# A change to a kernel

A Trainium2 kernel in raw Bass. Each change is traced through the code before it is run; then its result is given, and at the end why.

## The inputs

From the reference program:

~~~python
D_MODEL = 1024
BATCH = 1
SEQ = 256
DEPTH = 2
GRID_W = 64
NA_HEADS = 8
NA_HEAD_DIM = 64
NA_WIDTH = NA_HEADS * NA_HEAD_DIM
NA_KR_MAX = 8
NA_KW = 16
HY_WIDTH = 512
HY_SHORT = 3
HY_POS_BANDS = 16
HY_POS_DIM = 1 + 2 * HY_POS_BANDS
HY_FFN_HIDDEN = 64
HY_DECAY_TARGET = 1e-2
HY_FAST_PCT = 0.3
HY_SLOW_PCT = 1.5
HY_FILTER_SCALE = 0.03
N_BRANCHES = 2
IN_WIDTH = 3 * NA_WIDTH + 3 * HY_WIDTH + N_BRANCHES * D_MODEL
PEER_HEADS = 8
PEER_NKEYS = 128
PEER_N = PEER_NKEYS * PEER_NKEYS
PEER_DKEY = 256
PEER_TOPK = 16
PEER_CHUNK = 128
EPS = 1e-6
kernel_name = "hybrid_na_hyena_peer_encoder"
_drawn_inputs = setup_inputs
def setup_inputs(seed: int = 0) -> dict:
    key = jax.random.key(seed)
    ks = iter(jax.random.split(key, 32))
    def nrm(shape, scale):
        return jax.random.normal(next(ks), shape, jnp.float32) * scale
    return {
        "x": nrm((BATCH, SEQ, D_MODEL), 1.0),
        "norm1_g": 1.0 + nrm((DEPTH, D_MODEL), 0.02),
        "w_in": nrm((DEPTH, D_MODEL, IN_WIDTH), D_MODEL ** -0.5),
        "gate_b": nrm((DEPTH, N_BRANCHES, D_MODEL), 0.02),
        "na_q_g": 1.0 + nrm((DEPTH, NA_HEAD_DIM), 0.02),
        "na_k_g": 1.0 + nrm((DEPTH, NA_HEAD_DIM), 0.02),
        "na_rpb": nrm((DEPTH, NA_HEADS, 2 * NA_KR_MAX - 1, 2 * NA_KW - 1), 0.02),
        "hy_conv_w": nrm((DEPTH, HY_SHORT, 3 * HY_WIDTH), HY_SHORT ** -0.5),
        "hy_conv_b": nrm((DEPTH, 3 * HY_WIDTH), 0.02),
        "hy_w1": nrm((DEPTH, HY_POS_DIM, HY_FFN_HIDDEN), HY_POS_DIM ** -0.5),
        "hy_b1": nrm((DEPTH, HY_FFN_HIDDEN), 0.02),
        "hy_freq": 1.0 + nrm((DEPTH, HY_FFN_HIDDEN), 0.02),
        "hy_w2": nrm((DEPTH, HY_FFN_HIDDEN, HY_FFN_HIDDEN), HY_FFN_HIDDEN ** -0.5),
        "hy_b2": nrm((DEPTH, HY_FFN_HIDDEN), 0.02),
        "hy_w3": nrm((DEPTH, HY_FFN_HIDDEN, 2 * HY_WIDTH), HY_FILTER_SCALE * HY_FFN_HIDDEN ** -0.5),
        "hy_bias": nrm((DEPTH, HY_WIDTH), 1.0),
        "w_up_na": nrm((DEPTH, NA_WIDTH, D_MODEL), NA_WIDTH ** -0.5),
        "w_up_hy": nrm((DEPTH, HY_WIDTH, D_MODEL), HY_WIDTH ** -0.5),
        "w_out": nrm((DEPTH, D_MODEL, D_MODEL), D_MODEL ** -0.5),
        "norm2_g": 1.0 + nrm((DEPTH, D_MODEL), 0.02),
        "peer_wq": nrm((DEPTH, D_MODEL, PEER_HEADS * PEER_DKEY), D_MODEL ** -0.5),
        "peer_subkeys": nrm((DEPTH, PEER_HEADS, 2, PEER_NKEYS, PEER_DKEY // 2), (PEER_DKEY // 2) ** -0.5),
        "peer_u": nrm((DEPTH, PEER_N, D_MODEL), D_MODEL ** -0.5),
        "peer_v": nrm((DEPTH, PEER_N, D_MODEL), D_MODEL ** -0.5),
    }
def setup_inputs(seed=0):
    import zlib
    import numpy as np
    out = dict(_drawn_inputs(seed))
    spreads = {}
    factors = {'gate_b': 8.0,
     'na_q_g': 8.0,
     'na_k_g': 8.0,
     'na_rpb': 8.0,
     'hy_b1': 8.0,
     'hy_freq': 8.0,
     'hy_b2': 8.0,
     'norm2_g': 8.0,
     'peer_wq': 2.918,
     'peer_subkeys': 2.918,
     'peer_u': 3.248,
     'peer_v': 2.905}
    for name, (base, spread) in spreads.items():
        noise = np.random.default_rng([zlib.crc32(name.encode()), seed]).standard_normal(out[name].shape)
        drawn = base * np.exp(spread * noise) if base else spread * noise
        out[name] = __import__('jax').numpy.asarray(drawn.astype(out[name].dtype))
    for name, factor in factors.items():
        out[name] = (out[name] * factor).astype(out[name].dtype)
    return out
~~~

## The kernel

This version passes the check below. Parts that the changes do not touch are left out, as marked.

~~~python
import math
from contextlib import ExitStack
import numpy as np
import concourse.bass as bass
from concourse import mybir
from concourse.alu_op_type import AluOpType as ALU
P = 128
D = 1024
S = 256
DEPTH = 2
GRID_W = 64
ROWS = S // GRID_W
# ... lines 13 to 21 left out
NK = 128
TOPK = 16
EPS = 1e-6
KT = D // P
TT = S // P
RING = 4
HT = D // 2
T_QK, T_V, T_HY, T_GATE = 0, 8, 12, 24
T_UP, T_OUT, T_WQ, T_U = 40, 48, 56, 72
T_VT = T_U + NK
TILES = T_VT + NK
GROUPS = TILES // RING
AHEAD = 2
SORTED = 52
ROUTED = 60
FULL, SHORT = 3, 4
CANDS = FULL * TOPK + (TOPK - FULL) * SHORT
ONES = 8
LOW_AT = 80
PACE = 233
TOK = 4
PAIRS = TOK // 2
TGROUPS = S // TOK
LATE = NK - ROUTED
C_G1, C_G2, C_GB, C_QG, C_KG, C_CW, C_CB = 0, 8, 16, 32, 33, 34, 70
N_COLS = 82
QUAD = P // 4
WARM = 20
F32 = mybir.dt.float32
BF16 = mybir.dt.bfloat16
FP16 = mybir.dt.float16
F32R = mybir.dt.float32r
U32 = mybir.dt.uint32
# ... lines 55 to 60 stand in the diff
ROUTE_BANKS = (2, 3, 5, 7)
WEIGHT_SCALE = 2.0 ** 15
MAGIC = 1.5 * 2.0 ** 23
TWO_PI_HI = 6.28125
TWO_PI_LO = 2.0 * math.pi - TWO_PI_HI
PI_BELOW = 3.1415925
class Signal:
    def __init__(self, sem, per_layer):
        self.sem, self.per_layer = sem, per_layer
    def at(self, layer, count):
        return layer * self.per_layer + count
def encoder_kernel(nc, x_in, stream, subkeys, cols, ffn_cols, w1_in, w2_in, w3_in, skip_in, rpb_in,
                   pos_in, dft_in, decay_in, spread_in, mask_in, mats_in, iota_in, out):
    ctx = ExitStack()
    with ctx:
        def sb(name, shape, dt=F32):
            return ctx.enter_context(nc.sbuf_tensor(name, shape, dt))
        def sem(name):
            return ctx.enter_context(nc.semaphore(name))
        def sig(name, per_layer):
            return Signal(sem(name), per_layer)
        arena_at = (nc.sbuf_base + 31) // 32 * 32
        arena = sb("arena", [P, NK * S])
        ring = sb("ring", [P, RING, D])
# ... lines 85 to 87 left out
        w_hi = sb("w_hi", [P, 2 * AHEAD, HT], F32R)
        w_lo = sb("w_lo", [P, 2 * AHEAD, HT], F32R)
        experts_at = (nc.sbuf_base + 31) // 32 * 32
        e_hi = sb("e_hi", [P, AHEAD, S], F32R)
        e_lo = sb("e_lo", [P, AHEAD, S], F32R)
# ... lines 93 to 108 left out
        bank = [ctx.enter_context(nc.psum_tensor(f"bank{i}", [P, 512], F32)) for i in range(8)]
# ... lines 110 to 211 left out
        hi_ready = sig("hi_ready", 2 * TILES)
        lo_ready = [sig(f"lo_ready{half}", TILES) for half in range(2)]
        tile_done = sig("tile_done", TILES)
        e_hi_ready = sig("e_hi_ready", NK)
        e_lo_ready = sig("e_lo_ready", NK)
# ... lines 217 to 221 left out
        raw_hi_ready = sig("raw_hi_ready", 2 * KT)
        raw_ready = sig("raw_ready", 2 * KT)
# ... lines 224 to 304 left out
        def _(sp):
            def load(n, slot):
                sp.dma_start(ring[:, slot, :], stream[bass.ds(n, 1), :, :].rearrange("a p n -> (a p) n")
                             ).then_inc(ring_full[slot].sem, 16)
            def refill(turn, slot):
                for half in range(2):
                    sp.wait_ge(lo_ready[half].sem, turn * RING + (slot + 1 - RING))
                load(turn * RING + slot, slot)
            def layer_loads(l):
# ... lines 314 to 326 left out
                def taps(slot):
                    if slot == 0:
                        small(taps_in, spread, spread_in)
                    elif slot == 1:
                        small(taps_in, w3, w3_in[at].rearrange("a p b n -> (a p) b n"))
                    elif slot == 3:
                        small(taps_in, skip[0:1, :], skip_in[at, :])
                        small(taps_in, decay[:, :, :], decay_in)
                for slot in range(RING):
                    refill(l * GROUPS + 1, slot)
                    taps(slot)
                for r in range(ROWS):
                    for slot in (2 * (r % 2), 2 * (r % 2) + 1):
                        refill(l * GROUPS + 2 + r // 2, slot)
                        if slot % 2 == 0:
                            offsets(r)
                small(tables_in, mask, mask_in)
                for slot in range(RING):
                    refill(l * GROUPS + 4, slot)
                    if slot % 2 == 0:
                        two = slice(slot, slot + 2)
                        small(tables_in, dft[:, two, :, :], dft_in[:, two, :, :])
                with sp.Fori(l * GROUPS + 5, (l + 1) * GROUPS) as turn:
                    for slot in range(RING):
                        refill(turn, slot)
# ... lines 352 to 370 left out
            for l in range(DEPTH):
                layer_loads(l)
                if l + 1 < DEPTH:
                    for slot in range(RING):
                        refill((l + 1) * GROUPS, slot)
            for b in range(KT // 2):
                two = slice(2 * b, 2 * b + 2)
                sp.wait_ge(x_summed.sem, x_summed.at(DEPTH - 1, b + 1))
                sp.dma_start(out[:, two, :], xT[:, two, :]).then_inc(stored, 16)
            sp.wait_ge(stored, 16 * (KT // 2))
        def low_parts(eng, l, i, tile, halves=(0, 1)):
            for half in halves:
                eng.wait_ge(hi_ready.sem, hi_ready.at(l, i * (2 * RING) + (2 * tile + half + 1)))
                part_ = 2 * (tile % AHEAD) + half
                eng.tensor_tensor(w_lo[:, part_, :], ring[:, tile % RING, half * HT:(half + 1) * HT],
                                  w_hi[:, part_, :].bitcast(F32), ALU.subtract).then_inc(lo_ready[half].sem, 1)
        @block.gpsimd
        def _(pool):
            def low_half(l, tile, half, nr):
                pool.wait_ge(hi_ready.sem, hi_ready.at(l, nr))
                part_ = 2 * (tile % AHEAD) + half
                pool.tensor_tensor(w_lo[:, part_, :], ring[:, tile % RING, half * HT:(half + 1) * HT],
                                   w_hi[:, part_, :].bitcast(F32), ALU.subtract).then_inc(lo_ready[half].sem, 1)
            def pool_layer(l):
                if l:
                    pool.wait_ge(layer_chain, l)
                for half in range(2):
                    for tile in range(AHEAD):
# ... lines 399 to 405 stand in the diff
                    pool.wait_ge(e_hi_ready.sem, e_hi_ready.at(l, i * RING + (n + 1)))
                    pool.tensor_tensor(e_lo[:, n % AHEAD, :], experts[:, bass.ds(i * RING + n, 1), :].rearrange(
                        "p a t -> p (a t)"), e_hi[:, n % AHEAD, :].bitcast(F32), ALU.subtract
                        ).then_inc(e_lo_ready.sem, 1)
                expert_low(0, 0)
                expert_low(0, 1)
                low_parts(pool, l, 0, T_VT, [1])
                low_parts(pool, l, 0, T_VT + 1, [1])
                def v_low(i, n):
                    expert_low(i, n + AHEAD)
                    low_parts(pool, l, i, T_VT + n + AHEAD, [1])
                with pool.Fori(0, NK // RING - 1) as i:
                    for s in range(RING):
                        v_low(i, s)
                for n in range(NK - RING, NK - AHEAD):
                    v_low(0, n)
            for l in range(DEPTH):
                pool_layer(l)
        @block.scalar
        def _(act):
            steps = [0]
            def high_wait(l, i, tile):
                slot = ring_full[tile % RING]
                act.wait_ge(slot.sem, slot.at(l, i * 16 + 16 * (tile // RING + 1)))
                if tile >= AHEAD:
                    act.wait_ge(tile_done.sem, tile_done.at(l, i * RING + (tile + 1 - AHEAD)))
            def high_half(tile, half):
                nc.scalar.activation(w_hi[:, 2 * (tile % AHEAD) + half, :],
                                     ring[:, tile % RING, half * HT:(half + 1) * HT], ACT.Copy
                                     ).then_inc(hi_ready.sem, 1)
# ... lines 436 to 440 left out
            def act_layer(l):
# ... lines 442 to 455 left out
                def tile_wait(tile):
                    assert n_split[0] == tile + AHEAD
# ... lines 458 to 461 left out
                def raw_high(n, k, src):
                    gain = (C_G1, C_G2)[n - 1]
                    nc.scalar.activation(raw_hi[n][:, k, :], src, ACT.Copy,
                                         scale=col[:, gain + k:gain + k + 1]).then_inc(raw_hi_ready.sem, 1)
# ... lines 466 to 476 left out
                def square_pair(b):
                    if l:
                        act.wait_ge(raw_ready.sem, raw_ready.at(l, 2 * b + 2))
# ... lines 480 to 499 left out
                def first_half(tile):
                    slot = ring_full[tile]
                    if l:
                        act.wait_ge(slot.sem, slot.at(l, 16))
# ... lines 504 to 510 left out
                def second_half(tile):
                    if not l:
                        slot = ring_full[tile]
                        act.wait_ge(slot.sem, slot.at(l, 16))
# ... lines 515 to 517 left out
                def next_halves(tile, between):
                    slot = ring_full[tile]
                    act.wait_ge(slot.sem, slot.at(l, 16))
# ... lines 521 to 688 left out
                with act.Fori(2, (T_U - T_WQ) // RING) as w:
# ... lines 690 to 697 left out
                def first_low(i, n):
                    act.wait_ge(tile_done.sem, tile_done.at(l, i * RING + (T_U + n + 1)))
# ... lines 700 to 705 left out
                def gelus(first, count):
                    with act.Fori(0, count // RING) as i:
                        for s in range(RING):
                            first_low(i, first + s)
                            high_parts(l, i, T_U + first + s + AHEAD)
                            gelu(i, first + s - 2)
                def expert_high(i, n):
                    nc.scalar.activation(e_hi[:, n % AHEAD, :], experts[:, bass.ds(i * RING + n, 1), :].rearrange(
                        "p a t -> p (a t)"), ACT.Copy).then_inc(e_hi_ready.sem, 1)
                def late_gelu(i, n, to=fresh):
                    act.wait_ge(tile_done.sem, tile_done.at(l, i * RING + (T_U + ROUTED + n + 1)))
                    nc.scalar.activation(u_lo[:, n % 2, :], bank[n % 2][:, S:2 * S], ACT.Copy
                                         ).then_inc(u_lo_ready.sem, 1)
                    high_parts(l, i, T_U + ROUTED + n + AHEAD)
# ... lines 720 to 725 left out
                for n in range(RING):
                    first_low(0, n)
                    high_parts(l, 0, T_U + n + AHEAD)
                    if n >= 2:
                        gelu(0, n - 2)
                gelus(RING, SORTED - 3 * RING)
                for n in range(SORTED - 2 * RING, SORTED - RING - 1):
                    first_low(0, n)
                    high_parts(l, 0, T_U + n + AHEAD)
                    gelu(0, n - 2)
                n = SORTED - RING - 1
                high_parts(l, 0, T_U + n + AHEAD)
# ... lines 738 to 741 left out
                n = SORTED - RING
                high_parts(l, 0, T_U + n + AHEAD)
# ... lines 744 to 747 left out
                n = SORTED - RING + 1
                high_wait(l, 0, T_U + n + AHEAD)
                high_half(T_U + n + AHEAD, 0)
                gelu(0, n - 2)
                high_half(T_U + n + AHEAD, 1)
                first_low(0, n)
                for n in range(SORTED - RING + 2, SORTED):
                    first_low(0, n)
                    high_parts(l, 0, T_U + n + AHEAD)
                    gelu(0, n - 2)
                gelus(SORTED, ROUTED - SORTED)
# ... lines 759 to 763 left out
                with act.Fori(0, TGROUPS // RING) as i:
# ... lines 765 to 780 left out
                with act.Fori(0, NK // RING - 2) as i:
# ... lines 782 to 805 left out
        def _(dve):
# ... lines 807 to 810 left out
            def dve_layer(l):
# ... lines 812 to 822 left out
                def raw_low(n, k, src):
                    gain = (C_G1, C_G2)[n - 1]
                    V.scalar_tensor_tensor(raw_lo[n][:, k, :], src, col[:, gain + k:gain + k + 1],
                                           raw_hi[n][:, k, :].bitcast(F32), ALU.mult, ALU.subtract
                                           ).then_inc(raw_ready.sem, 1)
# ... lines 828 to 869 left out
                    return V.tensor_tensor(act_lo[:, k, :], src, act_hi[:, k, :].bitcast(F32), ALU.subtract)
                def attention_parts(p):
                    dve.wait_ge(pv_done.sem, pv_done.at(l, p + 1))
                    link(V.tensor_copy(attn_hi[:, p, :], attn_ps[p]))
                    V.tensor_tensor(attn_lo[:, p, :], attn_ps[p], attn_hi[:, p, :].bitcast(F32), ALU.subtract
                                    ).then_inc(attn_ready.sem, 1)
                def sine_argument(n, b):
                    dve.wait_ge(ffn_done.sem, ffn_done.at(l, n))
                    link(V.tensor_scalar(arg, bank[5][:, 0:P], ffn_col[:, b:b + 1], ffn_col[:, 1:2],
                                         ALU.add, ALU.mult))
                    link(V.tensor_scalar(turns, arg, 1.0 / (2.0 * math.pi), MAGIC, ALU.mult, ALU.add))
                    link(V.tensor_scalar(turns, turns, MAGIC, None, ALU.subtract))
                    link(V.scalar_tensor_tensor(arg, turns, -TWO_PI_HI, arg, ALU.mult, ALU.add))
                    link(V.scalar_tensor_tensor(arg, turns, -TWO_PI_LO, arg, ALU.mult, ALU.add))
                    V.tensor_scalar(arg, arg, PI_BELOW, -PI_BELOW, ALU.min, ALU.max
                                    ).then_inc(arg_ready.sem, 1)
                def sum_copy():
                    dve.wait_ge(v_sum.sem, v_sum.at(l - 1, 1))
                    V.tensor_scalar(v_out[:, 1, :], bank[5][:, :], 1.0 / WEIGHT_SCALE, None, ALU.mult
                                    ).then_inc(sum_by_dve.sem, 1)
                def x_pair(b):
                    return xT[:, 2 * b:2 * b + 2, :].rearrange("p a t -> p (a t)")
                def add_delta(b, dst):
                    dve.wait_ge(delta_done.sem, delta_done.at(l - 1, b + 1))
# ... lines 894 to 900 stand in the diff
                    sum_copy()
                    add_delta(0, x_pair(0))
                    add_delta(1, x_pair(1))
                    dve.wait_ge(tile_done.sem, tile_done.at(l - 1, TILES))
                    for j in range(2):
                        V.tensor_scalar(v_out[:, 3, j * S:(j + 1) * S], bank[7][:, j * S:(j + 1) * S],
                                        1.0 / WEIGHT_SCALE, None, ALU.mult).then_inc(sum_by_dve.sem, 1)
                    add_delta(2, x_pair(2))
                    add_delta(3, x_pair(3))
                    return
                pair_sum = norm_tmp[:, 0:2, :].rearrange("p a t -> p (a t)")
                if l:
                    sum_copy()
                for b0 in (0, 2):
                    for b in (b0, b0 + 1):
                        if l:
                            add_delta(b, delta[b][:, :])
                    for b in (b0, b0 + 1):
                        raw_low_pair(b)
                for b in range(KT // 2):
                    add_squares(b, pair_sum, bank[6 + b % 2][:, :])
                    if l:
                        V.tensor_copy(x_pair(b), delta[b][:, :]).then_inc(x_kept.sem, 1)
# ... lines 924 to 1050 left out
                def real_products(f):
                    for part_ in range(2):
                        ins = V.tensor_tensor(prod[:, f, part_, :], bank[4 + f][:, :], spectrum[:, part_, f, :],
# ... lines 1054 to 1086 left out
                def merged_low(m):
                    dve.wait_ge(merged_hi_ready.sem, merged_hi_ready.at(l, m + 1))
                    hi, lo = (act_hi, act_lo) if m < 4 else (merged_hi, merged_lo)
                    V.tensor_tensor(lo[:, m % 4, :], bank[m % 4][:, S:2 * S], hi[:, m % 4, :].bitcast(F32),
# ... lines 1091 to 1150 left out
                with dve.Fori(2, (T_U - T_WQ) // RING) as w:
# ... lines 1152 to 1166 left out
                before_exp = SORTED - RING
# ... lines 1168 to 1216 left out
                                             iota_ps.unsqueeze(1).to_broadcast(shape3), ALU.is_equal))
                        worked(232, before_exp)
                        pick4 = pick[:, :, :].rearrange("p (h k) a -> p h k a", h=PH)
                        link(V.tensor_tensor(pick4, pick4,
                                             index_ps[:, :, side, :].unsqueeze(2).to_broadcast(wide), ALU.mult))
                        worked(232, before_exp)
                        link(V.tensor_reduce(slots[:, tt, side, :], pick[:, :, :], AX, ALU.add))
                        worked(232, before_exp)
                best_v = best_all[:, :, :].rearrange("p t (h k) -> p (t h) k", k=TOPK)
                expd_v = expd[:, :, :].rearrange("p t (h k) -> p (t h) k", k=TOPK)
                shape = [P, TT * PH, TOPK]
                V.tensor_tensor(expd_v, best_v, best_v[:, :, 0:1].to_broadcast(shape), ALU.subtract
                                ).then_inc(best_ready.sem, 1)
                while summed[0] < before_exp + 1:
                    sum_first()
                pending[0] = 0
                dve.wait_ge(expd_ready.sem, expd_ready.at(l, 1))
                den = top_if[:, :, :, :].rearrange("p a b c -> p (a b c)")
                link(V.tensor_reduce(den[:, 0:16], expd_v, AX, ALU.add))
                link(V.reciprocal(den[:, 16:32], den[:, 0:16]))
                for tt in range(TT):
                    ins = V.scalar_tensor_tensor(
                        slots[:, tt, 2, :].rearrange("p (h k) -> p h k", k=TOPK),
# ... lines 1240 to 1245 stand in the diff
                    link(V.memset(experts[:, j0:j1, :], 1.0))
                    worked(27 * (j1 - j0), at_most)
                for j0 in range(ROUTED, LOW_AT, ONES):
                    ones(j0, min(j0 + ONES, LOW_AT), SORTED)
                while summed[0] < SORTED:
                    sum_first()
                pending[0] = 0
                for tt in range(TT):
                    dve.wait_ge(slotT_done.sem, slotT_done.at(l, tt + 1))
                    cols_ = slice(tt * P, (tt + 1) * P)
                    src = bank[6 + tt][:, 0:3 * P].rearrange("p (c t) -> p c t", c=3)
                    rest = bank[6 + tt][:, 3 * P:4 * P]
                    link(V.tensor_copy(slotT[:, 0:3, cols_], src))
                    link(V.tensor_tensor(rest, src[:, 2, :], slotT[:, 2, cols_], ALU.subtract))
                    link(V.tensor_copy(slotT[:, 3, cols_], rest))
                    worked(220, ROUTED)
                link(V.tensor_scalar(weight_ps.bitcast(U32), slotT[:, 2:2 + WEIGHT_PARTS, :].rearrange("p c t -> p (c t)").bitcast(U32),
                                     0, None, ALU.bitwise_or))
                V.drain().then_inc(route_done.sem, 1)
                worked(80, ROUTED)
                for j0 in range(LOW_AT + RING, NK, ONES):
                    ones(j0, min(j0 + ONES, NK), ROUTED)
                def one_hots(i, n):
# ... lines 1269 to 1328 left out
                with dve.Fori(0, TGROUPS // RING - 1) as i:
# ... lines 1330 to 1332 left out
                for n in range(LATE - AHEAD, LATE):
                    add_parts(0, n)
                    if n == LATE - AHEAD:
                        dve.wait_ge(lo_ready[0].sem, lo_ready[0].at(l, POOL_TILES))
                    low_parts(V, l, 0, POOL_TILES + n - (LATE - AHEAD), [0])
                    store_late(0, n, last_fresh)
                with dve.Fori(0, NK // RING - 1) as i:
                    for s in range(RING):
                        low_parts(V, l, i, T_VT + s + AHEAD, [0])
                for n in range(TILES - RING + AHEAD, TILES):
                    low_parts(V, l, 0, n, [0])
# ... lines 1344 to 1347 left out
        def _(pe):
            T = nc.tensor
            def pe_layer(l):
                def parts_ready(i, tile, half):
                    pe.wait_ge(lo_ready[half].sem, lo_ready[half].at(l, i * RING + (tile + 1)))
                def weights(part_, tile, k):
                    return part_[:, 2 * (tile % AHEAD) + k // 4, (k % 4) * P:(k % 4 + 1) * P]
                def product(out_, tile, j, k, start, stop, parts=(act_hi, act_lo)):
                    hi, lo = parts
                    T.matmul(out_, weights(w_hi, tile, j), hi[:, k, :], start=start, stop=False,
                             skip_group_check=True)
                    T.matmul(out_, weights(w_hi, tile, j), lo[:, k, :], start=False, stop=False,
                             skip_group_check=True)
                    return T.matmul(out_, weights(w_lo, tile, j), hi[:, k, :], start=False, stop=stop,
                                    skip_group_check=True)
                def raw_parts(n):
                    return raw_hi[n], raw_lo[n]
                def contract(out_, i, tile, wait=None, parts=(act_hi, act_lo)):
                    hi, lo = parts
                    for k in range(KT):
                        if k % 4 == 0:
                            pe.wait_ge(hi_ready.sem, hi_ready.at(l, i * (2 * RING) + (2 * tile + k // 4 + 1)))
                        if wait is not None:
                            wait(k)
                        for moving in (hi, lo):
                            T.matmul(out_, weights(w_hi, tile, k), moving[:, k, :], start=(k == 0 and moving is hi),
                                     stop=False, skip_group_check=True)
                    for k in range(KT):
                        if k % 4 == 0:
                            parts_ready(i, tile, k // 4)
                        ins = T.matmul(out_, weights(w_lo, tile, k), hi[:, k, :], start=False, stop=(k == KT - 1),
                                       skip_group_check=True)
                    return ins
                def wide_tile(out_, i, tile, both, wait=None):
                    for k in range(KT):
                        if k % 4 == 0:
                            parts_ready(i, tile, k // 4)
                        if wait is not None:
                            wait(k)
                        T.matmul(out_[:, 0:2 * S], weights(w_hi, tile, k), both[:, :, k, :],
                                 start=(k == 0), stop=False, skip_group_check=True)
                        ins = T.matmul(out_[:, 0:S], weights(w_lo, tile, k), both[:, 0, k, :],
                                       start=False, stop=(k == KT - 1), skip_group_check=True)
                    ins.then_inc(tile_done.sem, 1)
                def trunk_part(n):
                    def wait(k):
                        pe.wait_ge(raw_ready.sem, raw_ready.at(l, (n - 1) * KT + k + 1))
                    return wait
                def project(tile, m, wait=None, parts=(act_hi, act_lo)):
                    if m >= 4:
                        pe.wait_ge(tile_copied.sem, tile_copied.at(l, m - 3))
                    contract(bank[m % 4][:, 0:S], 0, tile, wait=wait, parts=parts).then_inc(tile_done.sem, 1)
                def mean_square(n):
                    pe.wait_ge(sum_ready.sem, sum_ready.at(l, n))
                    if n == 1:
                        if l:
                            pe.wait_ge(x_kept.sem, x_kept.at(l - 1, 4))
                        for tt in range(TT):
                            T.matmul(v_ms_ps[:, tt:tt + 1], norm_tmp[:, 1, tt * P:(tt + 1) * P],
                                     mean_all[:, 0:1], start=True, stop=True, skip_group_check=True)
                    T.matmul(bank[4][:, 0:S], mean_all, norm_tmp[:, 1, :], start=True, stop=True,
                             skip_group_check=True).then_inc(ms_done.sem, 1)
                def head_columns(i):
                    return by_head[:, QUAD - 2 - 2 * i:2 * QUAD - 2 - 2 * i]
                def spread_scales():
                    for i in range(2):
                        for j in range(4):
                            rows = slice(j * QUAD, (j + 1) * QUAD)
                            ins = T.matmul(bank[4 + j][:, i * S:(i + 1) * S], spread[rows, i, :],
                                           qk_tmp[rows, 2, :], start=True, stop=True)
                            if i:
# ... lines 1419 to 1445 stand in the diff
                    v_last(l - 1, NK - 1, 1)
                first_tiles(0, 0)
                if l:
                    turn_sums(l - 1, 1)
                first_tiles(1, 0)
                first_tiles(0, 1)
                first_tiles(1, 1)
                def first_mean(k):
                    if k == 4:
                        pe.wait_ge(mats_loaded, 16)
                        mean_square(1)
                for m in range(AHEAD, 8):
                    if m < 4 and l:
                        pe.wait_ge(x_kept.sem, x_kept.at(l - 1, m - 1))
                    if m == 7:
                        pe.wait_ge(net_in.sem, net_in.at(l, net_in.per_layer))
                    project(T_QK + m, m, first_mean if m == 3 else None, raw_parts(1))
                pe.wait_ge(v_scale_ready.sem, v_scale_ready.at(l, 1))
                for e in range(TT):
                    ins = T.matmul(bank[5][e * FFN:(e + 1) * FFN, 0:P], w1[0:POS, :], pos[0:POS, e, :],
                                   start=True, stop=True)
                ins.then_inc(ffn_done.sem, 1)
                for n in range(4):
                    if n == 1:
                        pe.wait_ge(tile_copied.sem, tile_copied.at(l, 8))
                        for i in range(2):
                            for j in range(4):
                                ins = T.matmul(bank[4][j * QUAD:(j + 1) * QUAD, 0:S], head_columns(i),
# ... lines 1474 to 1477 left out
                    for half in range(2):
                        parts_ready(0, T_V + n, half)
                        k, part_ = 2 * n + half, 2 * (n % AHEAD) + half
                        for tt in range(TT):
                            tokens = slice(tt * P, (tt + 1) * P)
                            T.matmul(bank[6 + tt][:, :], raw_hi[1][:, k, tokens], w_hi[:, part_, :],
                                     start=(k == 0), stop=False)
                            T.matmul(bank[6 + tt][:, :], raw_hi[1][:, k, tokens], w_lo[:, part_, :],
                                     start=False, stop=False)
                            ins = T.matmul(bank[6 + tt][:, :], raw_lo[1][:, k, tokens], w_hi[:, part_, :],
                                           start=False, stop=(k == KT - 1))
                    ins.then_inc(tile_done.sem, 1)
                    if n == 3:
                        pe.wait_ge(arg_ready.sem, arg_ready.at(l, 1))
                        pe.wait_ge(sin_done.sem, sin_done.at(l, 1))
                        for e in range(TT):
                            rows = slice(e * FFN, (e + 1) * FFN)
                            ins = T.matmul(bank[5][rows, 0:P], w2[rows, :], h1[rows, :], start=True, stop=True)
# ... lines 1496 to 1508 left out
                for n in range(4):
                    sd, e = n // TT, n % TT
                    rows = slice(e * FFN, (e + 1) * FFN)
                    T.matmul(bank[4 + n][:, :], h2[rows, :], w3_sd[rows, sd, :], start=True, stop=True
# ... lines 1513 to 1517 left out
                for n in range(4):
# ... lines 1519 to 1521 left out
                    ins = T.matmul(bank[4 + n][:, :], dft[:, ri, e, 0:P], filters[:, ri, e, :], start=True, stop=True)
                    ins.then_inc(spec_done.sem, 1)
                def head_pair(p):
                    if p:
                        pe.wait_ge(scores_ready.sem, scores_ready.at(l, 2 * p))
                    for qt in range(TT):
                        for j in range(2):
                            rows = slice(j * HD, (j + 1) * HD)
                            ins = T.matmul(bank[4 + j][:, qt * S:(qt + 1) * S], qk_n[rows, p, qt * P:(qt + 1) * P],
# ... lines 1531 to 1540 left out
                def turn_mixed():
                    pe.wait_ge(z_ready.sem, z_ready.at(l, 1))
                    pe.wait_ge(scores_ready.sem, scores_ready.at(l, NH))
                    for tt in range(TT):
                        for ct in range(4):
                            ins = T.transpose(bank[4 + tt][:, ct * P:(ct + 1) * P],
# ... lines 1547 to 1549 left out
                def mixed_spectrum(ri, e):
                    T.matmul(bank[4 + 2 * ri + e][:, :], dft[:, ri, e, 0:P], z_tok[:, e, :], start=True, stop=True
                             ).then_inc(zf_done.sem, 1)
                for h in range(NH):
# ... lines 1554 to 1557 left out
                    for qt in range(TT):
                        for kt in range(TT):
                            ins = T.transpose(bank[6][:, kt * S + qt * P:kt * S + (qt + 1) * P],
# ... lines 1561 to 1576 left out
                    for kt in range(TT):
                        for j in range(2):
                            g = h - 1 + j
                            ins = T.matmul(attn_ps[h // 2][j * HD:(j + 1) * HD, :], v_tok[:, kt, g * HD:(g + 1) * HD],
                                           probs_T[:, j, kt, :], start=(kt == 0), stop=(kt == TT - 1))
                    ins.then_inc(pv_done.sem, 1)
                def up(n, wait=None):
                    for j in (0, 1):
# ... lines 1585 to 1589 left out
                        parts_ready(0, T_UP + n, j)
                        for k in range(4):
# ... lines 1592 to 1594 left out
                            ins = product(bank[m % 4][:, 0:S], T_UP + n, 4 * j + k, first + k, k == 0, k == 3,
# ... lines 1596 to 1604 left out
                for ct in range(4):
                    for e in range(TT):
                        for ri in range(2):
                            ins = T.matmul(bank[4 + ct][:, e * P:(e + 1) * P],
# ... lines 1609 to 1611 left out
                for j in (0, 1):
                    pe.wait_ge(up_used.sem, up_used.at(l, 8 + j - 3))
                    parts_ready(0, T_UP + 4, j)
                for k in range(4):
                    pe.wait_ge(hyena_ready.sem, hyena_ready.at(l, k + 1))
                    for j in (0, 1):
                        ins = product(bank[(8 + j) % 4][:, 0:S], T_UP + 4, 4 * j + k, 4 + k, k == 0, k == 3)
# ... lines 1619 to 1622 left out
                def out_product(m, k):
                    if k % 4 == 0:
                        parts_ready(0, T_OUT + m, k // 4)
                    if m == 0:
                        pe.wait_ge(up_used.sem, up_used.at(l, 8 + k + 1))
                    return product(bank[4 + m % 4][:, 0:S], T_OUT + m, k, k % 4, k == 0, k == KT - 1,
                                   (act_hi, act_lo) if k < 4 else (merged_hi, merged_lo))
                def second_out_high(k):
                    if k == 0:
                        pe.wait_ge(hi_ready.sem, hi_ready.at(l, 2 * (T_OUT + 1) + 1))
                    for moving in (act_hi, act_lo):
                        T.matmul(bank[5][:, 0:S], weights(w_hi, T_OUT + 1, k), moving[:, k, :],
                                 start=(k == 0 and moving is act_hi), stop=False, skip_group_check=True)
                def second_out_low(k):
                    if k == 0:
                        parts_ready(0, T_OUT + 1, 0)
                    T.matmul(bank[5][:, 0:S], weights(w_lo, T_OUT + 1, k), act_hi[:, k, :], start=False, stop=False,
                             skip_group_check=True)
# ... lines 1641 to 1656 left out
                with pe.Fori(1, (T_U - T_WQ) // RING) as w:
# ... lines 1658 to 1661 left out
                for n in range(8):
# ... lines 1663 to 1667 left out
                    for c in range(4):
                        m = 4 * g + c
                        ins = T.matmul(bank[4 + g][:, c * P:(c + 1) * P], q2T[:, m, tt * P:(tt + 1) * P],
                                       subk[:, m, :], start=True, stop=True)
                    ins.then_inc(score_done.sem, 1)
                def u_tile(i, s, first):
                    if first + s >= 4:
                        pe.wait_ge(gelu_done.sem, gelu_done.at(l, i * RING + (first + s - 3)))
                    wide_tile(bank[s % 4], i, T_U + first + s, both_acts)
                def late_tile(i, n):
                    pe.wait_ge(gelu_done.sem, gelu_done.at(l, i * RING + (ROUTED + n - (3 if n < AHEAD else 1))))
                    wide_tile(bank[n % 2], i, T_U + ROUTED + n, both_acts)
                def routing_weights(i, n):
                    pe.wait_ge(onehot_ready.sem, onehot_ready.at(l, i * RING + (n + 1)))
                    for t in range(TOK):
                        for c in range(WEIGHT_PARTS):
                            ins = T.matmul(bank[ROUTE_BANKS[n]][:, t * NK:(t + 1) * NK], onehot_i[:, n % BURST, t // 2, :, t % 2],
# ... lines 1685 to 1687 left out
                def v_tile(i, n):
                    first = i is None and n == 0
                    i = 0 if i is None else i
                    pe.wait_ge(e_lo_ready.sem, e_lo_ready.at(l, i * RING + (n + 1)))
                    for half in range(2):
                        parts_ready(i, T_VT + n, half)
                        if first and half:
                            pe.wait_ge(late_stored.sem, late_stored.at(l, LATE - AHEAD))
                        ins = v_half(n, half, first, False)
# ... lines 1697 to 1700 left out
                with pe.Fori(0, SORTED // RING - 1) as i:
# ... lines 1702 to 1704 left out
                for tt in range(TT):
                    for c in range(3):
                        ins = T.transpose(bank[6 + tt][:, c * P:(c + 1) * P], slots[:, tt, c, :], identity)
                    ins.then_inc(slotT_done.sem, 1)
                with pe.Fori(0, (ROUTED - SORTED) // RING) as i:
                    for s in range(RING):
                        u_tile(i, s, SORTED)
# ... lines 1712 to 1714 left out
                with pe.Fori(0, TGROUPS // RING) as i:
# ... lines 1716 to 1718 left out
                        late_tile(i, n + AHEAD)
                for n in range(LATE - AHEAD, LATE):
                    late_tile(0, n)
                pe.wait_ge(score_copied.sem, score_copied.at(l, 8))
                for n in range(RING):
                    v_tile(None, n)
                with pe.Fori(0, NK // RING - 2) as i:
                    for s in range(RING):
                        v_tile(i, RING + s)
                v_tile(None, NK - RING)
                v_last(l, NK - 3, 0)
                v_last(l, NK - 3, 1)
                v_last(l, NK - 2, 0)
                v_last(l, NK - 1, 0)
                v_last(l, NK - 2, 1)
            def v_half(n, half, first, last):
                part_ = 2 * (n % AHEAD) + half
                for tt in range(TT):
                    tokens = slice(tt * P, (tt + 1) * P)
                    for w_, e_ in ((w_hi, e_hi), (w_lo, e_hi), (w_hi, e_lo)):
                        ins = T.matmul(bank[4 + 2 * half + tt][:, :], e_[:, n % AHEAD, tokens], w_[:, part_, :],
                                       start=first and w_ is w_hi and e_ is e_hi, stop=last and e_ is e_lo,
                                       skip_group_check=True)
# ... lines 1742 to 1752 stand in the diff
                    ins.then_inc((half_done if n < NK - 1 else v_sum).sem, 1)
            def turn_sums(l, half):
                both = l == DEPTH - 1
                pe.wait_ge(sum_by_act.sem, sum_by_act.at(l, 1 + (half if both else 2 * half)))
                pe.wait_ge(sum_by_dve.sem, sum_by_dve.at(l, 1 + (half if both else 0)))
                for ct in range(4):
                    for tt in range(TT):
                        at = (ct % 2) * S + tt * P
                        ins = T.transpose(delta[2 * half + ct // 2][:, at:at + P],
                                          v_out[:, 2 * half + tt, ct * P:(ct + 1) * P], identity)
                    if ct % 2:
                        ins.then_inc(delta_done.sem, 1)
            def final_turns(l):
                for tt in range(TT):
                    for b in (2, 3):
                        if tt == 0:
                            pe.wait_ge(sum_by_act.sem, sum_by_act.at(l, 2))
                        else:
                            pe.wait_ge(sum_by_dve.sem, sum_by_dve.at(l, b))
                        for j in range(2):
                            at = j * S + tt * P
                            ins = T.transpose(delta[b][:, at:at + P],
                                              v_out[:, 2 + tt, (2 * b - 4 + j) * P:(2 * b - 3 + j) * P], identity)
# ... lines 1776 to 1778 left out
            for _ in range(WARM):
                T.matmul(bank[0][:, 0:P], w_rest[:, :], w_rest[:, :], start=True, stop=True)
# ... lines 1781 to 1785 left out
def constants():
# ... lines 1787 to 1791 left out
    lo, hi = math.log(1e-2) / 1.5, math.log(1e-2) / 0.3
    deltas = np.linspace(lo, hi, HW, dtype=f32)
# ... lines 1794 to 1798 left out
    half = np.stack([np.cos(theta.T), -np.sin(theta.T)])[:, 0:P].reshape(2, P, P, TT) / S
# ... lines 1800 to 1807 left out
    for half in range(2):
# ... lines 1809 to 1831 left out
def kernel(**inputs):
# ... lines 1833 to 1854 left out
    arrays = {
        "x_in": a["x"][0].T.reshape(KT, P, S).transpose(1, 0, 2),
# ... lines 1857 to 1871 left out
    return np.ascontiguousarray(y.transpose(1, 0, 2).reshape(D, S).T[None])
~~~

## The check

Each version is built for the chip and then run in the instruction-level simulator with its race detector on. The run must end, and the outputs must be finite and agree with the reference within bounds. A version can fail by a data race, a semaphore race, a deadlock, NaN or inf, wrong values, a read of memory that it has not written, or a refusal by the build. The simulator fills memory that was never written with NaN and refuses most reads of bytes that still belong to an earlier tile.

## Change 1, to the kernel above

~~~diff
--- before.py
+++ after.py
@@ -55,6 +55,8 @@
 ACT = mybir.ActivationFunctionType
 AX = mybir.AxisListType.X
 POOL_TILES = T_VT
+EXP_TILE = T_U + SORTED - RING + 1 + AHEAD
+assert EXP_TILE % RING == RING - 1
 LOWEST = -3.0e38
 WEIGHT_PARTS = 2
 BURST = RING
@@ -399,7 +401,14 @@
                         low_half(l, tile, half, AHEAD * half + tile + 1)
                 for tile in range(AHEAD, RING):
                     low_parts(pool, l, 0, tile)
-                with pool.Fori(1, POOL_TILES // RING) as i:
+                with pool.Fori(1, EXP_TILE // RING) as i:
+                    for s in range(RING):
+                        low_parts(pool, l, i, s)
+                for tile in range(EXP_TILE // RING * RING, EXP_TILE):
+                    low_parts(pool, l, 0, tile)
+                low_parts(pool, l, 0, EXP_TILE, [1])
+                pool.wait_ge(lo_ready[0].sem, lo_ready[0].at(l, EXP_TILE + 1))
+                with pool.Fori((EXP_TILE + 1) // RING, POOL_TILES // RING) as i:
                     for s in range(RING):
                         low_parts(pool, l, i, s)
                 def expert_low(i, n):
@@ -894,7 +903,7 @@
                     V.tensor_tensor(dst, delta[b][:, :], x_pair(b), ALU.add).then_inc(x_summed.sem, 1)
                 def raw_low_pair(b):
                     for j in range(2):
-                        dve.wait_ge(raw_hi_ready.sem, raw_hi_ready.at(l, 2 * b + 2 if l else 2 * b + j + 1))
+                        dve.wait_ge(raw_hi_ready.sem, raw_hi_ready.at(l, 2 * b + j + 1))
                         src = delta[b][:, j * S:(j + 1) * S] if l else xT[:, 2 * b + j, :]
                         raw_low(1, 2 * b + j, src)
                 if l == DEPTH:
@@ -1240,6 +1249,8 @@
                         expd[:, tt, :].rearrange("p (h k) -> p h k", k=TOPK), WEIGHT_SCALE,
                         den[:, 16 + 8 * tt:24 + 8 * tt].unsqueeze(2).to_broadcast([P, PH, TOPK]), ALU.mult, ALU.mult)
                 ins.then_inc(slots_ready.sem, 1)
+                dve.wait_ge(lo_ready[0].sem, lo_ready[0].at(l, EXP_TILE))
+                low_parts(V, l, 0, EXP_TILE, [0])
                 dve.wait_ge(slots_ready.sem, slots_ready.at(l, 1))
                 worked(250, SORTED)
                 def ones(j0, j1, at_most):
@@ -1419,27 +1430,21 @@
                                 ins.then_inc(spread_done.sem, 1)
                 def first_tiles(tile, half):
                     ks = range(4 * half, 4 * half + 4)
-                    if l == 0:
-                        parts_ready(0, tile, half)
-                        for k in ks:
-                            pe.wait_ge(raw_ready.sem, raw_ready.at(l, k + 1))
-                            ins = product(bank[tile][:, 0:S], tile, k, k, k == 0, k == KT - 1, raw_parts(1))
-                    else:
-                        hi, lo = raw_parts(1)
-                        out_ = bank[tile][:, 0:S]
-                        pe.wait_ge(hi_ready.sem, hi_ready.at(l, AHEAD * half + tile + 1))
-                        for k in ks:
-                            pe.wait_ge(raw_hi_ready.sem, raw_hi_ready.at(l, k + 1))
-                            T.matmul(out_, weights(w_hi, tile, k), hi[:, k, :], start=(k == 0), stop=False,
-                                     skip_group_check=True)
-                            if k == ks[0]:
-                                parts_ready(0, tile, half)
-                            T.matmul(out_, weights(w_lo, tile, k), hi[:, k, :], start=False, stop=False,
-                                     skip_group_check=True)
-                        for k in ks:
-                            pe.wait_ge(raw_ready.sem, raw_ready.at(l, k + 1))
-                            ins = T.matmul(out_, weights(w_hi, tile, k), lo[:, k, :], start=False,
-                                           stop=(k == KT - 1), skip_group_check=True)
+                    hi, lo = raw_parts(1)
+                    out_ = bank[tile][:, 0:S]
+                    pe.wait_ge(hi_ready.sem, hi_ready.at(l, AHEAD * half + tile + 1))
+                    for k in ks:
+                        pe.wait_ge(raw_hi_ready.sem, raw_hi_ready.at(l, k + 1))
+                        T.matmul(out_, weights(w_hi, tile, k), hi[:, k, :], start=(k == 0), stop=False,
+                                 skip_group_check=True)
+                        if k == ks[0]:
+                            parts_ready(0, tile, half)
+                        T.matmul(out_, weights(w_lo, tile, k), hi[:, k, :], start=False, stop=False,
+                                 skip_group_check=True)
+                    for k in ks:
+                        pe.wait_ge(raw_ready.sem, raw_ready.at(l, k + 1))
+                        ins = T.matmul(out_, weights(w_hi, tile, k), lo[:, k, :], start=False,
+                                       stop=(k == KT - 1), skip_group_check=True)
                     ins.then_inc((half_done, tile_done)[half].sem, 1)
                 if l:
                     turn_sums(l - 1, 0)
@@ -1742,11 +1747,23 @@
                     if last and half and tt == 0:
                         ins.then_inc(early_sum.sem, 1)
                 return ins
+            def last_first_half(l):
+                part_, slot = 2 * ((NK - 1) % AHEAD), (NK - 1) % AHEAD
+                for tt in range(TT):
+                    for w_ in (w_hi, w_lo):
+                        T.matmul(bank[4 + tt][:, :], e_hi[:, slot, tt * P:(tt + 1) * P], w_[:, part_, :],
+                                 start=False, stop=False, skip_group_check=True)
+                pe.wait_ge(e_lo_ready.sem, e_lo_ready.at(l, NK))
+                for tt in range(TT):
+                    ins = T.matmul(bank[4 + tt][:, :], e_lo[:, slot, tt * P:(tt + 1) * P], w_hi[:, part_, :],
+                                   start=False, stop=True, skip_group_check=True)
+                return ins
             def v_last(l, n, half):
                 if half == 0:
-                    pe.wait_ge(e_lo_ready.sem, e_lo_ready.at(l, n + 1))
+                    (pe.wait_ge(e_lo_ready.sem, e_lo_ready.at(l, n + 1)) if n < NK - 1 else
+                     pe.wait_ge(e_hi_ready.sem, e_hi_ready.at(l, n + 1)))
                 pe.wait_ge(lo_ready[half].sem, lo_ready[half].at(l, T_VT + n + 1))
-                ins = v_half(n, half, False, n == NK - 1)
+                ins = v_half(n, half, False, n == NK - 1) if half or n < NK - 1 else last_first_half(l)
                 if half:
                     ins.then_inc(tile_done.sem, 1)
                 else:
~~~

### Trace

1. The hunks, in order.
- a. `EXP_TILE = T_U + SORTED - RING + 1 + AHEAD` = 72+52-4+1+2 = 123; 123 % 4 = 3 meets the assert.
- b. The Pool loop over tiles 4..199 is split; Pool skips half 0 of tile 123 and gains a wait on `lo_ready[0]`. Touches `w_lo`, `ring`, `hi_ready`, `lo_ready`.
- c. `raw_low_pair` waits `raw_hi_ready` at 2b+j+1 for every layer. Touches `delta[b]`, `raw_hi`, `raw_lo`.
- d. DVE waits `lo_ready[0]` at 123 and makes half 0 of tile 123.
- e. `first_tiles` uses the l>0 path for layer 0 too. Banks 0, 1; `hi_ready`, `raw_hi_ready`, `raw_ready`.
- f. `last_first_half` and a changed wait in `v_last`. Banks 4, 5; `e_hi`, `e_lo`, slot 1, part 2.

2. Hunk b, counts. T_VT = 200, TILES = 328. `Fori(1, 30)` covers tiles 4..119; `range(120, 123)` covers 120..122; then half 1 of 123; `Fori(31, 50)` covers 124..199. In the loop, `hi_ready.at(l, i*8 + 2s + half + 1)` equals 2(4i+s)+half+1, the same number the static calls form: 243 for tile 121 half 0. For tile 123: slot 3, parts 2 and 3, `hi_ready` 247 and 248. Every tile half still gets one increment, so 328 per layer holds on both semaphores.

3. Can `lo_ready[0]` now be met by the wrong increment? Pool raises it to 123 with tile 122 half 0. DVE waits `lo_ready[0].at(l, EXP_TILE)` = 123 before its own increment to 124. Pool waits `.at(l, EXP_TILE + 1)` = 124 before tile 124 half 0 raises it to 125. Increments 123, 124 and 125 are chained across the two engines. PE's `parts_ready` for tile 123 waits 124; SP's `refill(31, 3)` waits 31*4+3+1-4 = 124 in layer 0, so `ring` slot 3 is not reloaded before DVE has read it. In layer 1 all values shift by 328, and `refill` with turn 82+31 gives 452 = 328+124.

4. Hunk d, the write of `w_lo[:, 2, :]`. The last reader is PE on tile 121. ACT's `high_wait` for tile 123 waits `tile_done` 122, then `high_half(123, 0)` raises `hi_ready` to 247, which DVE waits for. That chain orders the overwrite. DVE already runs this same `low_parts` instruction for half 0 from tile 200 on, with SBUF operands starting at partition 0.

5. Does the new DVE position close a cycle? Upstream needs: `lo_ready[0]` 123 needs ACT's high parts of tile 122 (n = 48); `hi_ready` 247 needs `high_wait` at n = 49, so `tile_done` 122, U tile 49 finished on PE. U tile 49 waits `gelu_done` 46, which ACT issues by n = 47. DVE has summed at least `before_exp + 1` = 49 first parts before this point (`while summed[0] < before_exp + 1`). On ACT, `high_half(123, 0)` comes before `gelu(0, 47)`, so it needs no sum beyond those 49. PE's loop at line 1701 runs U tiles 4..51. Lines 1702 to 1704, with the loop's body and the `slots_ready` wait behind it, are left out; `slots_ready` is incremented before the new waits, so it does not need them. Downstream: PE tile 123 (U tile 51) stalls for DVE's instruction, and Pool tiles from 124 stall too; nothing DVE waits for earlier needs U tile 51. Whether `worked` emits a sum between lines 1233 and 1240: `pending[0] = 0` and no `worked` call stands there. No cycle follows from the printed lines.

6. Hunk e, layer 0. `hi_ready` at AHEAD*half+tile+1 gives 1, 2, 3, 4 for (0,0), (1,0), (0,1), (1,1); Pool's `low_half(l, tile, half, AHEAD * half + tile + 1)` uses that numbering in every layer, layer 0 included. The removed block held `parts_ready` and `raw_ready` waits; both remain, before the `w_lo` matmul and before the `lo` matmuls. `raw_hi[1][:, k]` is read after `raw_hi_ready` k+1, the count DVE already used for layer 0. `start=(k == 0)` falls once per bank, on the first matmul. This hunk closes.

7. Hunk f. For n = 127, half 0: `e_hi_ready` 128 covers `e_hi[:, 1]`; `lo_ready[0]` 328 covers `w_lo` part 2 and, through `hi_ready`, `w_hi`; `e_lo_ready` 128 precedes the `e_lo` matmuls. Six matmuls into banks 4 and 5, as `v_half` issued, all with `start=False`, in another order. `v_sum` now sits on the bank 5 matmul, last issued; the Trainium skill, "TensorE: Matmul & The Clock Gate", states that matmuls finish in program order, so bank 4 is complete as well. The later `v_last(127, 1)` reads `e_lo` behind the same PE wait. `early_sum` needs `half`, untouched.

8. Hunk c, layer 0. The value 2b+j+1 is unchanged.

9. Hunk c, layer 1. Old waits: 2, 2, 4, 4, 6, 6, 8, 8. New waits: 1, 2, 3, 4, 5, 6, 7, 8. `delta[b]` is the output of `T.transpose` in `turn_sums`, so it lies in PSUM. It holds 2*S = 512 fp32 columns, 2 KiB per partition on 128 partitions: one whole bank, both j halves inside it. `add_delta(b, delta[b][:, :])` leaves the layer's input there; the SBUF copy `x_pair(b)` is written only later, after `add_squares`, by the copy that raises `x_kept`.

10. What do the two counts order? `raw_high` raises `raw_hi_ready` once per k. For b = 0: count 1 marks k = 0 done, count 2 marks k = 1 done. DVE at j = 0 now waits for 1 only and reads `delta[0][:, 0:256]`. At that moment ACT's next `raw_high`, k = 1, is free to run. Its source lines (466 to 476) are left out. The printed lines narrow it: `raw_low` subtracts `raw_hi[k]` from `src * gain`, so ACT rounds the same summed values, and until the `x_kept` copy those exist only in `delta[0][:, 256:512]`. `square_pair` waits `raw_ready.at(l, 2 * b + 2)` only `if l`, the matching guard in the other direction, and the removed wait was raised to 2b+2 only where `src` is `delta`.

11. Is a read beside a read on disjoint columns harmless? The Trainium skill, "PSUM — Partial Sum Buffer", states that a ScalarE read and a VectorE read on one bank and quadrant collide even at different columns, and that guarding goes by bank. No wait holds ACT's k = 1 read behind DVE's j = 0 read in the passing code, since that DVE read itself waited for count 2, and the diff adds none. Nothing orders DVE's j = 0 read after count 2 any more. The two accesses to the bank of `delta[0]` are unordered; the same holds for b = 1, 2, 3 at counts 3, 5, 7.

12. Weighing. Steps 2 to 8 close; the stall in step 5 rests partly on omitted lines but shows no cycle. The lowered wait in layer 1 leaves ACT and DVE on one PSUM bank with no order on any schedule, first at b = 0, j = 0 at the start of layer 1. The data read would be right in the simulator, so the fault should surface as a bank conflict from the race detector. The forecast is a data race.

Verdict before the run: it fails with a data race (chance of passing: 25 in 100).

### Result

The version failed with a data race.

~~~text
PsumBankConflict: PSUM bank conflict (core 0): DVE READ(bank2) and the earlier Activation READ(bank2) both use PSUM bank 2, partitions 0-31, and nothing orders them: the earlier instruction is Activation instruction #1210 and engine DVE is only synchronized with Activation instructions through #1209.
Prior Instruction I-1815 : ACT Activation out=[dt.float32r@raw_hi1_51_set+256:[[2048, 128], [1, 256]]] in=[dt.float32@bank2_set+256:[[512, 128], [1, 256]], 0, dt.float32@cols_sb_set+83:[[164, 128], [1, 1]], 0] func=ActivationFunctionType.Copy  update:S[raw_hi_ready]++1
Current Instruction I-4556 : DVE TensorScalarPtr wait:S[raw_hi_ready]>=17 out=[dt.float32r@raw_lo1_52_set:[[2048, 128], [1, 256]]] in=[dt.float32@bank2_set:[[512, 128], [1, 256]], dt.float32@cols_sb_set+82:[[164, 128], [1, 1]], dt.float32@raw_hi1_51_set:[[2048, 128], [1, 256]]] op0=AluOpType.mult reverse0=False op1=AluOpType.subtract reverse1=False apply_transpose=False is_tensor_scalar_addr=False is_scalar_tensor_tensor=True is_tensor_tensor_scan=False negate_second_output=False  update:S[raw_ready]++1
~~~

## Trying a fix

Steps 9 to 11 found this fault. The message's raw_hi_ready>=17 is 16 + 1, layer 1 with b = 0, j = 0; ACT instruction #1210 reads bank2 from column 256, the k = 1 read of delta[0], while DVE is synchronized through #1209 only. The layer 1 count must return to 2 * b + 2.

~~~diff
--- before.py
+++ after.py
@@ -904,5 +904,5 @@
                 def raw_low_pair(b):
                     for j in range(2):
-                        dve.wait_ge(raw_hi_ready.sem, raw_hi_ready.at(l, 2 * b + j + 1))
+                        dve.wait_ge(raw_hi_ready.sem, raw_hi_ready.at(l, 2 * b + 2 if l else 2 * b + j + 1))
                         src = delta[b][:, j * S:(j + 1) * S] if l else xT[:, 2 * b + j, :]
                         raw_low(1, 2 * b + j, src)
~~~

With counts 18, 20, 22 and 24 in layer 1, both ACT reads of each delta bank precede the DVE reads, as in the passing version; layer 0 keeps its counts, where the source is xT in SBUF. No semaphore total changes. The risk is a second fault that the race hid: the new DVE half of tile 123 among left-out lines, or the reordered last_first_half. The printed chains for both hold, so a pass is likely. Chance of passing: 85 in 100.

The patched version passed the check.

The pass confirms that the wait in `raw_low_pair` was the whole fault the check could see; the patched version was not run on a chip. It cures the fault by ordering both DVE reads of each `delta` bank after ACT's pair. It gives up hunk c, and with it the overlap of DVE's first read with ACT's second. The other hunks stay; no run tested any of them alone.

## Why change 1 failed

The deciding rule is in the Trainium skill, "PSUM — Partial Sum Buffer": two engines on one bank and quadrant collide, read against read and at disjoint columns included. In the passing kernel `2 * b + 2 if l` kept the engines apart, since each increment comes with the completion of ACT's activation.

A chip would be harmed whenever the two reads overlap: that page reports status 1004 and mostly wrong read data. Overlap is possible, since the lowered count releases DVE just as ACT may start the next k (not run).

The trace in hindsight. Step 11 decided it, applying the bank rule to the wait lowered in step 9.

Steps 9 to 11 rested on left-out lines: the shape of `delta`, ACT's source for `raw_high`, and the absence of an ACT wait. The message bears out all three for b = 0. Step 5 took "issues by n = 47" and the placing of U tiles 48..51 partly from left-out lines; the patched version keeps that DVE stall and ends in the simulator without deadlock. Step 11's conflicts for b = 1, 2, 3 were not shown by a run of their own.

To carry over. When a change lowers a wait count or drops an `if l` branch from it, check whether an operand read or written after the wait lies in PSUM in that branch, and whether that leaves it unordered with any other engine's access to the same bank and quadrant. A wait that looks larger than the data needs may be keeping two readers of one bank apart.
